# A change to a kernel

A Trainium2 kernel in raw Bass. Each change is traced through the code before it is run; then its result is given, and at the end why.

## The inputs

From the reference program:

~~~python
D_MODEL = 1024
BATCH = 1
SEQ = 256
DEPTH = 2
DEC_BATCH = 1
DEC_SEQ = 64
PAST_LEN = 512
CHUNK = 64
N_EVEN = (DEPTH + 1) // 2
N_ODD = DEPTH // 2
EPS = 1e-6
A_HEADS = 8
A_HEAD_DIM = 64
A_W = A_HEADS * A_HEAD_DIM
IDX_HEADS = 4
IDX_DIM = 64
TOPK_MAX = 256
Q_BLOCK = 64
N_BUCKETS = 32
MAX_DISTANCE = 128
B_HEADS = 4
B_KEY_DIM = 64
B_VAL_DIM = 128
B_KW = B_HEADS * B_KEY_DIM
B_VW = B_HEADS * B_VAL_DIM
B_GATE_RANK = 16
B_GATE_TAU = 16.0
C_HEADS = 8
C_HEAD_DIM = 128
C_W = C_HEADS * C_HEAD_DIM
CONV_WIDTH = 4
CONV_CH = 3 * C_W
D_FF = 2816
EVEN_SIZES = (A_W, A_W, A_W, IDX_HEADS * IDX_DIM, IDX_DIM, IDX_HEADS, B_KW, B_KW, B_VW, B_VW, B_GATE_RANK)
EVEN_IN = 3 * A_W + IDX_HEADS * IDX_DIM + IDX_DIM + IDX_HEADS + 2 * B_KW + 2 * B_VW + B_GATE_RANK
ODD_SIZES = (CONV_CH, C_W, C_HEADS, C_HEADS)
ODD_IN = CONV_CH + C_W + 2 * C_HEADS
kernel_name = 'streaming_dsa_gla_gdn_macaron_step'
~~~

The reference program's inputs, by name, type and shape:

~~~text
x_prompt: float32 [1, 256, 1024]
x_sample: float32 [1, 64, 1024]
cache_attn_k: float32 [1, 1, 512, 8, 64]
cache_attn_v: float32 [1, 1, 512, 8, 64]
cache_idx_k: float32 [1, 1, 512, 64]
state_gla: float32 [1, 1, 4, 64, 128]
state_delta: float32 [1, 1, 8, 128, 128]
state_conv: float32 [1, 1, 3, 3072]
ffn_norm: float32 [2, 2, 1024]
ffn_w_gate: float32 [2, 2, 1024, 2816]
ffn_w_up: float32 [2, 2, 1024, 2816]
ffn_w_down: float32 [2, 2, 2816, 1024]
mix_norm: float32 [2, 1024]
ev_w_in: float32 [1, 1024, 3412]
ev_q_norm: float32 [1, 64]
ev_k_norm: float32 [1, 64]
rel_bias: float32 [32, 8]
ev_gate_w2: float32 [1, 16, 256]
ev_gate_b2: float32 [1, 256]
ev_gla_norm: float32 [1, 128]
ev_w_out: float32 [1, 1024, 1024]
od_w_in: float32 [1, 1024, 4112]
od_conv_w: float32 [1, 4, 3072]
od_a_log: float32 [1, 8]
od_dt_bias: float32 [1, 8]
od_norm: float32 [1, 128]
od_w_out: float32 [1, 1024, 1024]
~~~

## The kernel

This version passes the check below. Parts that the changes do not touch are left out, as marked.

~~~python
from contextlib import ExitStack
import concourse.bass as bass
from concourse import mybir
ALU = mybir.AluOpType
ACT = mybir.ActivationFunctionType
F32 = mybir.dt.float32
F32R = mybir.dt.float32r
AX = mybir.AxisListType.X
P = 128
D = 1024
KT = D // P
TP, TS = 256, 64
T = TP + TS
# ... lines 14 to 16 left out
NCH = T // CH
# ... lines 18 to 20 left out
EPS = 1e-6
# ... lines 22 to 25 left out
A_H, A_D, A_PAIRS = 8, 64, 4
# ... lines 27 to 31 left out
C_H, C_D, C_PAIRS = 8, 128, 4
N_BUCKETS, MAX_DIST = 32, 128
# ... lines 34 to 46 left out
N_EV = 2 * len(EV_LOADS)
OD_TILES = list(range(8, 16)) + list(range(0, 8)) + list(range(16, 32))
N_OD = len(OD_TILES)
GU_FFN = [0, 22 + 14, 22 + 14 + 22, 22 + 14 + 22 + 22 + 16]
GU_EV = 22
# ... lines 52 to 57 stand in the diff
def bucket_runs():
    def bucket(rel):
        n, half = abs(rel), N_BUCKETS // 2
        exact = half // 2
        if n >= exact:
            j = max(j for j in range(half - exact + 1) if n ** exact >= exact ** exact * (MAX_DIST // exact) ** j)
            n = min(half - 1, exact + j)
        return n + (half if rel > 0 else 0)
# ... lines 66 to 73 left out
def build(nc, I, O):
    with ExitStack() as ctx:
# ... lines 76 to 79 left out
        PS = ctx.enter_context(nc.psum_tensor("PS", [P, 8 * 512], F32))
# ... lines 81 to 93 left out
        xT, _ = place("xT", KT, T)
# ... lines 95 to 102 left out
        rs, _ = place("rs", 1280)
# ... lines 104 to 110 left out
        def bank(b, n=512, at=0):
            return PS[:, b * 512 + at:b * 512 + at + n]
        def banks(b, m, n):
            return PS[:, b * 512:(b + m) * 512].rearrange("p (a c) -> p a c", a=m)[:, :, 0:n]
        def view(t, at, *dims):
            n = 1
            for d in dims:
                n *= d
            flat = t[:, at:at + n]
            if len(dims) == 1:
                return flat
            names = "abcd"[:len(dims)]
            return flat.rearrange(f"p ({' '.join(names)}) -> p {' '.join(names)}",
                                  **{n_: d for n_, d in zip(names, dims)})
        act = view(RA, 0, FT, T)
        squares = view(RA, 0, KT, T)
# ... lines 127 to 142 left out
        square = view(RB, n, T); n += T
# ... lines 144 to 193 left out
        Dm = view(RB, n, NCH, C_PAIRS, P); n += 2560
# ... lines 195 to 200 left out
        colG = view(RB, n, 2, NCH, C_PAIRS); n += 40
        egc = view(RB, n, NCH, C_PAIRS); n += 20
        ncol = view(RB, n, NCH, C_PAIRS); n += 20
        bhalf = view(RB, n, NCH, C_PAIRS); n += 20
        klc = view(RB, n, NCH, C_PAIRS); n += 20
# ... lines 206 to 209 left out
        cv = view(RB, n, 3, C_PAIRS, NCH, P); n += 24 * T
# ... lines 211 to 213 left out
        uT = view(RB, n, NCH, C_PAIRS, P); n += 2560
        At = view(RB, n, NCH, C_PAIRS, P); n += 2560
        Kl = view(RB, n, NCH, C_PAIRS, P); n += 2560
        lm_at = n
        Lm = view(RB, n, NCH, C_PAIRS, P); n += 2560
        Vb = Lm
        assert n <= high_at, n
        tT = view(RA, 0, NCH, C_PAIRS, P)
        yT = view(RA, 2560, NCH, C_PAIRS, P)
        vnew = view(RA, 5120, C_PAIRS, 2, P)
        Rr = view(RA, 6144, C_PAIRS, P)
# ... lines 225 to 236 left out
        tanh_g = view(rs, 0, 2, T)
        gated = view(rs, 640, 2, T)
# ... lines 239 to 263 left out
        sq_done, total_ready, norm_sum, norm_recip, norm_rstd, h_ready = (sem(s) for s in (
            "sq_done", "total_ready", "norm_sum", "norm_recip", "norm_rstd", "h_ready"))
        consts = sem("consts")
        params_in, x_in, caches_in, small_in, out_sem = (sem(s) for s in (
            "params_in", "x_in", "caches_in", "small_in", "out_sem"))
# ... lines 269 to 314 left out
                if DN_FFN[f] <= n < DN_FFN[f] + KT:
                    return lo_done, halves_before(f, FT + n - DN_FFN[f] + 1)
            return dn_done, n + 1
        X_FFN = [0, 16, 24, 40]
        X_EV, X_OD = 8, 32
# ... lines 320 to 326 stand in the diff
        s = {k: sem("ev_" + k) for k in names.split()}
        names = ("evac ab_in ab_pe conv th silu zero_v masks g1 g2 g_rows col_pe cols_ready row_pe "
                 "row_used dexp sq sum recip rstd kq_ready kk_pe kk_used kt_evac vt_pe "
                 "vt_evac t1 u1_pe u1_evac bm y_pe y_evac t_pe u_pe t_upd u_upd cs_pe cs_evac eg qe ks_pe r_ready "
                 "vn_pe vn_evac o_pe s_pe s_upd osq osum orecip orstd osp zt og states ds_in gexp spread")
# ... lines 332 to 334 left out
        def _(sp):
            def load_gu(n):
                if n >= 2:
                    sp.wait_ge(*gu_free(n - 2))
                for dst, src in gu_source(n):
                    sp.dma_start(dst, src).then_inc(gu_loaded[n % 2], 16)
            def load_dn(n):
                if n >= 2:
                    sp.wait_ge(*dn_free(n - 2))
                dst, src = dn_source(n)
                sp.dma_start(dst, src).then_inc(dn_loaded[n % 2], 16)
            def ffn(f, following):
                wg, wu = ffn_w(I["ffn_w_gate"], f), ffn_w(I["ffn_w_up"], f)
                with sp.Fori(1, FT // 2) as i:
                    for slot in range(2):
                        sp.wait_ge(lo_done, halves_before(f, slot - 1) + 4 * i)
                        for j, w in enumerate((wg, wu)):
                            dst = gu[:, slot, j * 1024:(j + 1) * 1024].rearrange("p (k c) -> p k c", k=KT)
                            sp.dma_start(dst, w[:, :, bass.ds(256 * i + P * slot, P)]).then_inc(gu_loaded[slot], 16)
# ... lines 354 to 359 left out
                with sp.Fori(1, KT // 2) as i:
                    for slot in range(2):
                        sp.wait_ge(lo_done, halves_before(f, FT + slot - 1) + 4 * i)
                        sp.dma_start(dn[:, slot, :].rearrange("p (k c) -> p k c", k=FT),
                                     wd[:, :, bass.ds(256 * i + P * slot, P)]).then_inc(dn_loaded[slot], 16)
# ... lines 365 to 370 stand in the diff
            sp.dma_start(ipn, I["cache_idx_k"][0, 0].rearrange("(t p) d -> p t d", p=P)).then_inc(caches_in, 16)
            sp.dma_start(Sg5,
                         I["state_gla"][0, 0].rearrange("(a b) d e -> a (b d) e", b=2).rearrange("a q e -> q a e")).then_inc(caches_in, 16)
            sp.dma_start(w2[0:B_RANK, :], I["ev_gate_w2"][0]).then_inc(caches_in, 16)
            ffn(0, GU_EV)
# ... lines 376 to 379 left out
            sp.wait_ge(gu_done, GU_EV + len(EV_LOADS))
# ... lines 381 to 385 left out
            sp.wait_ge(x_upd, X_FFN[1] + 2)
            sp.wait_ge(out_sem, 16 * 8)
            sp.dma_start(Sd[:, 1, :, :], I["state_delta"][0, 0].rearrange("h d e -> d h e")).then_inc(o["ds_in"], 16)
            ffn(2, GU_OD)
            sp.wait_ge(x_upd, X_OD + 2)
            for at, c0, width in ((0, 4 * D, 16), (16, 4 * D, 16), (32, 4 * D + C_H, C_H)):
                sp.dma_start(wab[:, :, at:at + width],
# ... lines 393 to 397 left out
            sp.wait_ge(gu_done, GU_OD + 16)
# ... lines 399 to 404 left out
        def _(pe):
            mm, tr = pe.matmul, pe.transpose
            def prologue():
                pe.wait_ge(consts, 1)
                pe.wait_ge(x_in, 32)
                for i in range(3):
                    rows = P if i < 2 else TS
                    for half in range(2):
                        for k in range(4):
                            ins = tr(bank(2 * i + half)[:, k * P:k * P + rows],
                                     xnat[0:rows, i, (4 * half + k) * P:(4 * half + k + 1) * P], ident[0:rows, 0:rows])
                        ins.then_inc(pro_pe, 1)
                pe.wait_ge(params_in, 16 * 11)
                tr(bank(6)[:, 0:54], rs[0:54, 0:P], ident[0:54, 0:54])
                tr(bank(6)[:, 54:150], rs[0:96, P:2 * P], ident[0:96, 0:96])
                tr(bank(6)[:, 150:222], rs[0:72, 2 * P:3 * P], ident[0:72, 0:72]).then_inc(pro_pe, 1)
            def norm(r):
                if r == 0:
                    pe.wait_ge(pro_evac, 7)
                    for k in range(KT):
                        if k % 2 == 0:
                            pe.wait_ge(sq_done, k // 2 + 1)
                        ins = mm(bank(6, T), ones[:, :], squares[:, k, :], start=(k == 0), stop=(k == KT - 1))
# ... lines 428 to 495 left out
            def even():
# ... lines 497 to 507 left out
                for l in range(len(EV_LOADS)):
# ... lines 509 to 514 left out
                        combine_x()
                    if l == 6:
                        raw_scores_y()
                    if l == 7:
                        combine_y()
# ... lines 520 to 527 stand in the diff
                attention()
                pe.wait_ge(s["ob_ready"], 4)
                pe.wait_ge(s["pv_evac"], 5)
                project_out(DN_EV, X_EV)
            def key_token_rows():
# ... lines 533 to 549 left out
            def combine_x():
                pe.wait_ge(s["raw_used"], 1)
                pe.wait_ge(s["dwi_ready"], 1)
# ... lines 553 to 561 left out
            def combine_y():
                pe.wait_ge(s["raw_used"], 2)
                pe.wait_ge(s["comb_used"], 1)
                weigh(4, bank(7)[CH:P, :], lambda p: rYS[:, p, 0:512])
                weigh(4, bank(4)[CH:P, 0:64], lambda p: rYS[:, p, 512:NK_S])
                weigh(1, bank(4)[0:CH, 128:256], lambda p: rY1[:, p, :], s["comb"])
            def head_sums(squared, free, n_free, done):
                pe.wait_ge(free, n_free)
                for p in range(4):
                    pe.wait_ge(squared, p + 1)
# ... lines 572 to 578 stand in the diff
            def token_rows():
                pe.wait_ge(s["ev_evac"], N_EV)
                pe.wait_ge(s["k_ready"], 4)
                pe.wait_ge(s["gate_used"], 1)
                for name, first, src, done in (("v", 0, T_V, s["vtr"]), ("k", 4, T_K, s["ktr"])):
# ... lines 584 to 589 left out
            def gla():
                pe.wait_ge(s["q_ready"], 8)
# ... lines 592 to 687 left out
                scores(4)
                turn(4)
                values(4)
            def odd():
                for l in range(16):
# ... lines 693 to 712 stand in the diff
                value_rows((4,))
                recurrence()
                pe.wait_ge(o["og"], NCH)
                project_out(DN_OD, X_OD)
            def gates():
# ... lines 718 to 730 left out
            def gate_rows(half):
                if half == 0:
                    pe.wait_ge(o["cols_ready"], 1)
                else:
                    pe.wait_ge(o["row_used"], 1)
                    pe.wait_ge(o["eg"], 1)
                for h in range(4):
                    ins = mm(bank(4 + h, T), ident[0:C_H, 4 * half + h:4 * half + h + 1].to_broadcast([C_H, P]),
                             growv(2)[0:C_H, :], start=True, stop=True)
# ... lines 740 to 747 stand in the diff
                             start=True, stop=True)
# ... lines 749 to 755 stand in the diff
                             ident[:, :], start=True, stop=True)
                ins.then_inc(o["spread"], 1)
            def kview(p, c):
                return cv[:, 1, p, c, :]
            def qview(p, c):
                return cv[:, 0, p, c, :]
            def key_products():
                pe.wait_ge(o["kq_ready"], 4)
                for c in range(NCH):
# ... lines 765 to 767 left out
                    for p in range(C_PAIRS):
# ... lines 769 to 772 left out
            def first_inverse():
                for c in range(NCH):
                    pe.wait_ge(o["t1"], c + 1)
                    if c == 0:
                        pe.wait_ge(o["kt_evac"], NCH)
                    else:
                        pe.wait_ge(o["u1_evac"], c)
                    for p in range(C_PAIRS):
                        ins = tr(bank(7)[:, p * P:(p + 1) * P], tT[:, c, p, :], ident[:, :])
                    ins.then_inc(o["u1_pe"], 1)
            def double_inverse(level):
                def y(c):
# ... lines 785 to 790 left out
                    for p in range(C_PAIRS):
                        ins = mm(bank(4 + m % 2)[:, p * P:(p + 1) * P], Dm[:, c, p, :], uT[:, c, p, :], start=True, stop=True)
                    ins.then_inc(o["y_pe"], 1)
                def tu(c):
# ... lines 795 to 798 left out
                    if level < 4:
                        if m:
                            pe.wait_ge(o["t_upd"], m)
                        for p in range(C_PAIRS):
# ... lines 803 to 806 left out
                    for p in range(C_PAIRS):
                        ins = mm(bank(7)[:, p * P:(p + 1) * P], tT[:, c, p, :], yT[:, c, p, :], start=True, stop=True)
                    ins.then_inc(o["u_pe"], 1)
                if level == 0:
                    pe.wait_ge(o["u1_evac"], NCH)
# ... lines 812 to 817 left out
            def value_rows(chunks):
                for c in chunks:
# ... lines 820 to 824 left out
                    for p in range(C_PAIRS):
                        ins = tr(bank(c % 4)[:, p * P:(p + 1) * P], cv[:, 2, p, c, :], ident[:, :])
                    ins.then_inc(o["vt_pe"], 1)
            def out_sums(n_):
                pe.wait_ge(o["osq"], n_ + 1)
                for p in range(C_PAIRS):
# ... lines 831 to 833 left out
            def out_rstd(n_):
# ... lines 835 to 837 left out
                for p in range(C_PAIRS):
# ... lines 839 to 841 left out
            def recurrence():
                pe.wait_ge(o["u_upd"], 5 * NCH)
                pe.wait_ge(o["vt_evac"], NCH)
                pe.wait_ge(o["qe"], C_PAIRS)
# ... lines 846 to 848 left out
                for n_, c in enumerate(CHUNK_ORDER):
# ... lines 850 to 854 left out
                    for p in range(C_PAIRS):
# ... lines 856 to 863 left out
                    for p in range(C_PAIRS):
                        ins = mm(bank(1)[:, p * P:(p + 1) * P], uT[:, c, p, :], Rr[:, p, :], start=True, stop=True)
# ... lines 866 to 869 left out
                    for p in range(C_PAIRS):
# ... lines 871 to 877 left out
                    for p in range(C_PAIRS):
# ... lines 879 to 895 left out
            def epilogue():
                pe.wait_ge(x_upd, X_FFN[3] + 2 + KT)
                for i in range(3):
                    rows = P if i < 2 else TS
                    for half in range(2):
                        for k in range(4):
                            ins = tr(bank(2 * i + half)[0:rows, k * P:(k + 1) * P],
                                     xT[:, 4 * half + k, i * P:i * P + rows], ident[:, :])
# ... lines 904 to 914 left out
        def _(sc):
            act_ = sc.activation
            steps = [0]
            def link(ins):
                steps[0] += 1
                ins.then_inc(act_step, 1)
                sc.wait_ge(act_step, steps[0])
            def copy(out, in_, scale=1.0):
                return act_(out, in_, ACT.Copy, scale=scale)
            def prologue():
# ... lines 925 to 930 left out
                for r0, r1, at, src in rows:
                    sc.dma_start(rs[r0:r1, at:at + P], src).then_inc(params_in, 16)
                for row, name in ((C_QN, "ev_q_norm"), (C_KN, "ev_k_norm")):
                    for par in range(2):
                        sc.dma_start(rs[row:row + 1, par * A_D:(par + 1) * A_D], I[name]).then_inc(params_in, 16)
# ... lines 936 to 939 left out
                for i in range(3):
                    n_ = P if i < 2 else TS
                    for half in range(2):
                        sc.wait_ge(pro_pe, 2 * i + half + 1)
                        copy(xT[:, 4 * half:4 * half + 4, i * P:i * P + n_],
                             bank(2 * i + half).rearrange("p (k c) -> p k c", k=4)[:, :, 0:n_]).then_inc(pro_evac, 1)
                sc.wait_ge(pro_pe, 7)
                copy(cols[:, 0:222], bank(6, 222)).then_inc(pro_evac, 1)
            def root(r):
                sc.wait_ge(norm_recip, r + 1)
                act_(rstd, rstd, ACT.Sqrt).then_inc(norm_rstd, 1)
            def split_gate_up(f, slot, c, i):
# ... lines 952 to 965 left out
                for j in range(2):
                    copy(w_parts[:, slot, 0, j * 1024:(j + 1) * 1024], gu[:, slot, j * 1024:(j + 1) * 1024])\
                        .then_inc(hi_done, 1)
            def split_down(f, slot, m, i):
# ... lines 970 to 975 left out
                for j in range(2):
                    w = slice(j * FT * P // 2, (j + 1) * FT * P // 2)
                    copy(w_parts[:, slot, 0, w], dn[:, slot, w]).then_inc(hi_done, 1)
            def split_mix(n, t):
# ... lines 980 to 984 left out
                for half in range(2):
                    if t >= 2 and half == 0:
# ... lines 987 to 989 left out
                    copy(w_mix[:, j, 0, half * 512:(half + 1) * 512].rearrange("p (k c) -> p k c", k=4),
                         raw[:, 4 * half:4 * half + 4, :]).then_inc(mix_hi, 1)
            def h_high(r, h32):
                for k in range(KT):
                    sc.wait_ge(h_made, KT * (r // 3) + k + 1)
                    copy(h_hi[:, k, :], h32[:, k, :]).then_inc(h_hi_done, 1)
            def ffn(f, gain, x_base):
                def tanh(slot, c, i):
                    sc.wait_ge(scaled, FT * f + 1 + c + 2 * i)
# ... lines 999 to 1009 stand in the diff
                with sc.Fori(0, FT // 2 - 1) as i:
                    split_gate_up(f, 0, 2, i)
                    tanh(1, 1, i)
                    split_gate_up(f, 1, 3, i)
# ... lines 1014 to 1022 left out
            def even():
                split_mix(GU_EV, 0)
                split_mix(GU_EV, 1)
                for p in range(A_PAIRS):
                    sc.wait_ge(s["kct_pe"], p + 1)
                    copy(kcT[:, p, :], bank(p)).then_inc(s["kct_evac"], 1)
                sc.wait_ge(s["kct_pe"], 5)
                copy(kiT[0:IDX_D, TP:TP + PAST], bank(7)[0:IDX_D, :])
                copy(kiT[IDX_D:P, TP:TP + PAST], bank(7)[0:IDX_D, :]).then_inc(s["kct_evac"], 1)
                root(NORM_EV)
                h_high(NORM_EV, h32_even)
                for l, tiles in enumerate(EV_LOADS):
                    for j, done in ((0, gu_half), (1, gu_done)):
# ... lines 1036 to 1039 left out
                        if T_VB <= t < T_VB + 4:
                            dst = vbx[:, (t - T_VB) // 2, :, (t % 2) * CH:(t % 2 + 1) * CH]
                            copy(dst, bank(t % 4, T).rearrange("p (c t) -> p c t", t=CH)).then_inc(s["ev_evac"], 1)
                        else:
                            copy(pr[0:w, t, :], bank(t % 4, T)[0:w, :]).then_inc(s["ev_evac"], 1)
# ... lines 1045 to 1049 left out
                    if l == 5:
                        for p in range(4):
                            sc.wait_ge(s["ev_evac"], T_Q + p + 1)
                            act_(sqE[:, p, :], pr[:, T_Q + p, :], ACT.Square).then_inc(s["qsq"], 1)
# ... lines 1054 to 1059 left out
                    if l == 9:
                        sc.wait_ge(s["qsum"], 1)
                        for p in range(4):
                            act_(sqE[:, p, :], pr[:, T_K + p, :], ACT.Square).then_inc(s["ksq"], 1)
                        sc.wait_ge(s["qk_recip"], 1)
                        act_(rs[:, 0:4 * T], rs[:, 0:4 * T], ACT.Sqrt).then_inc(s["qk_rstd"], 1)
                    if l == 11:
                        sc.wait_ge(s["qk_recip"], 2)
                        act_(rs[:, 0:4 * T], rs[:, 0:4 * T], ACT.Sqrt).then_inc(s["qk_rstd"], 1)
                sc.wait_ge(s["g_neg"], 1)
                link(act_(gx2, gx2, ACT.Exp))
                act_(gx2, gx2, ACT.Ln, bias=1.0).then_inc(s["g_ln"], 1)
                for name, dst, first in (("v", vtok, 0), ("k", ktok, 4)):
                    for i in range(3):
                        n_ = P if i < 2 else TS
                        sc.wait_ge(s[name + "tr"], i + 1)
                        copy(dst[0:n_, i, :], bank(first + i)[0:n_, :]).then_inc(s[name + "tok_evac"], 1)
# ... lines 1077 to 1084 left out
                copy(vp, PS[:, 0:1280].rearrange("p (u e) -> p u e", e=P)).then_inc(s["vp_evac"], 1)
                sc.wait_ge(s["kl_pe"], 1)
                copy(kl_bd, PS[:, 1536:2816].rearrange("p (a c e) -> p a c e", a=2, e=P)).then_inc(s["kl_evac"], 1)
                sc.wait_ge(s["go_pe"], 1)
                for p in range(B_PAIRS):
                    copy(oT[:, 4 + 2 * p:6 + 2 * p, :].rearrange("p a (c t) -> p c a t", t=CH),
# ... lines 1091 to 1093 left out
                act_(sqE, oT[:, 4:8, :], ACT.Square).then_inc(s["gsq"], 1)
# ... lines 1095 to 1097 left out
                act_(rs[:, 0:4 * T], rs[:, 0:4 * T], ACT.Sqrt).then_inc(s["grstd"], 1)
# ... lines 1099 to 1104 left out
                def turned(b):
# ... lines 1106 to 1109 left out
                    for kt, bk in enumerate([[4], [5], [4, 5], [4, 5], [5, 6, 7, 0, 1]][b]):
                        w = min(P, nk - kt * P)
                        ins = copy(pT[0:w, pt_slot(b) + kt, :], bank(bk)[0:w, :])
# ... lines 1113 to 1124 left out
            def odd():
                def tile_out(t):
# ... lines 1127 to 1130 left out
                    if t < 24:
                        if t >= 4:
                            sc.wait_ge(o["conv"], t - 3)
                        copy(qp[:, t % 4, 3:259], bank(t % 4, TP))
                        copy(qp[:, t % 4, 262:326], bank(t % 4)[:, TP:T]).then_inc(o["evac"], 1)
                    else:
                        copy(zT[:, t - 24, :], bank(t % 4, T)).then_inc(o["evac"], 1)
# ... lines 1138 to 1142 left out
                def square(g):
                    sc.wait_ge(o["silu"], 4 * g + 4)
                    if g:
                        sc.wait_ge(o["sum"], g)
                    act_(sq4, group(g), ACT.Square).then_inc(o["sq"], 1)
                def root(g):
                    sc.wait_ge(o["recip"], g + 1)
                    act_(hcol[:, g, :], hcol[:, g, :], ACT.Sqrt).then_inc(o["rstd"], 1)
# ... lines 1151 to 1155 left out
                    link(act_(growv(1)[0:C_H, :], growv(1)[0:C_H, :], ACT.Exp))
                    act_(growv(1)[0:C_H, :], growv(1)[0:C_H, :], ACT.Ln, bias=1.0).then_inc(o["g2"], 1)
                for t in range(N_OD):
                    tile_out(t)
                    if t == 1:
# ... lines 1161 to 1204 stand in the diff
                        sc.wait_ge(o["y_pe"], m + 1)
                        if level:
                            sc.wait_ge(o["u_pe"], m - NCH + 1)
                        copy(yT[:, c, :, :], bank(4 + m % 2).rearrange("p (a c) -> p a c", a=4)).then_inc(o["y_evac"], 1)
                sc.wait_ge(o["bm"], 25)
                for c in range(NCH):
                    sc.wait_ge(o["vt_pe"], c + 1)
                    for p in range(C_PAIRS):
                        ins = copy(Vb[:, c, p, :], bank(c % 4)[:, p * P:(p + 1) * P], bhalf[:, c, p:p + 1])
# ... lines 1214 to 1219 left out
                for n_, c in enumerate(CHUNK_ORDER):
# ... lines 1221 to 1223 left out
                    for par in range(2):
                        h = slice(par * CH, (par + 1) * CH)
                        ins = copy(vnew[h, :, par, :], bank(1)[h, :].rearrange("p (a e) -> p a e", a=4))
# ... lines 1227 to 1231 left out
                    copy(oT[:, :, c * CH:(c + 1) * CH], bank(2).rearrange("p (h t) -> p h t", t=CH))
                    act_(sqO, bank(2), ACT.Square).then_inc(o["osq"], 1)
                root_out(NCH - 1)
                sc.wait_ge(o["cs_pe"], 1)
                copy(csr[0:6, 0:2048], PS[0:6, 0:2048])
                copy(csr[0:6, 2048:3072], PS[0:6, 3072:4096]).then_inc(o["cs_evac"], 1)
            def epilogue():
                for i in range(3):
                    n_ = P if i < 2 else TS
                    for half in range(2):
                        sc.wait_ge(pro_pe, 7 + 2 * i + half + 1)
                        copy(ytok[0:n_, i, half * 512:(half + 1) * 512], bank(2 * i + half)[0:n_, :])\
# ... lines 1244 to 1253 left out
            root(NORM_OD)
# ... lines 1255 to 1260 left out
        def _(ve):
            tt, ts, stt, cp = ve.tensor_tensor, ve.tensor_scalar, ve.scalar_tensor_tensor, ve.tensor_copy
            steps = [0]
            def link(ins):
                steps[0] += 1
                ins.then_inc(dve_step, 1)
                ve.wait_ge(dve_step, steps[0])
            def mean_square_recip(r):
                ve.wait_ge(norm_sum, r + 1)
                link(ts(rstd, bank(6, T), 1.0 / D, EPS, ALU.mult, ALU.add))
                ve.reciprocal(rstd, rstd).then_inc(norm_recip, 1)
                ve.wait_ge(norm_rstd, r + 1)
            def norm(r, gain, h32, h_lo_):
                mean_square_recip(r)
                for k in range(KT + 1):
                    if k < KT:
                        stt(h32[:, k, :], xT[:, k, :], cols[:, gain + k:gain + k + 1], rstd, ALU.mult, ALU.mult)\
# ... lines 1278 to 1282 left out
            def split(f, raw, slot, c, i):
                for j in range(2):
                    half = raw[:, slot, j * raw.shape[2] // 2:(j + 1) * raw.shape[2] // 2]
                    w = slice(j * raw.shape[2] // 2, (j + 1) * raw.shape[2] // 2)
                    ve.wait_ge(hi_done, halves_before(f, c) + 1 + j + 4 * i)
                    tt(w_parts[:, slot, 1, w], half, w_parts[:, slot, 0, w].bitcast(F32), ALU.subtract).then_inc(lo_done, 1)
            def ffn(f, gain):
                act_hi_32 = act_hi[:, :].bitcast(F32)
                mids = (2 * FT + KT) * f
                def activate(slot, c, i):
# ... lines 1293 to 1297 left out
                    stt(gated[:, slot, :], tanh_g[:, slot, :], 1.0, gated[:, slot, :], ALU.add, ALU.mult)\
# ... lines 1299 to 1307 left out
                def residual(slot, m, i):
# ... lines 1309 to 1312 left out
                    stt(xm, tanh_g[:, slot, :], 0.25, xm, ALU.mult, ALU.add).then_inc(x_upd, 1)
                xf = xT[:, :, :].rearrange("p k t -> p (k t)")
                for k in range(KT):
                    ve.wait_ge(h_hi_done, KT * NORM_FFN[f] + k + 1)
                    stt(h_lo[:, k, :], xT[:, k, :], cols[:, gain + k:gain + k + 1], h_hi[:, k, :].bitcast(F32),
# ... lines 1318 to 1338 left out
            def residual(base_dn):
                for m in range(KT):
                    ve.wait_ge((dn_half, dn_done)[m % 2], half_count(base_dn, m))
                    tt(xT[:, m, :], bank(4 + m % 2, T), xT[:, m, :], ALU.add).then_inc(x_upd, 1)
# ... lines 1343 to 1346 left out
            def even():
# ... lines 1348 to 1370 left out
                tt(dwi, istk.unsqueeze(1).to_broadcast([P, 10, CH]),
                   wcol.rearrange("p c a -> p (c a)").unsqueeze(2).to_broadcast([P, 10, CH]), ALU.mult)\
                    .then_inc(s["dwi_ready"], 1)
# ... lines 1374 to 1377 left out
                def penalty(pen, work):
                    ts(pen[0:CH, :], work, TAKEN, -BIG, ALU.not_equal, ALU.mult)
                    return ts(pen[CH:P, :], work, TAKEN, -BIG, ALU.not_equal, ALU.mult)
# ... lines 1381 to 1384 left out
                cp(workX[0:CH, 0:192], bank(7)[0:CH, 0:192]).then_inc(s["comb_used"], 1)
                ve.wait_ge(s["comb_used"], 1)
# ... lines 1387 to 1390 left out
                cp(workY[CH:P, 0:512], bank(7)[CH:P, :])
                cp(workY[CH:P, 512:NK_S], bank(4)[CH:P, 0:64])
                cp(workY[0:CH, 0:128], bank(4)[0:CH, 128:256]).then_inc(s["comb_used"], 1)
                ve.wait_ge(s["comb_used"], 2)
                take8(workY, TOP_P // 8)
# ... lines 1396 to 1402 stand in the diff
                take8(workY, left // 2)
                ve.wait_ge(s["qk_rstd"], 1)
                ve.wait_ge(s["zero"], 2)
                for p in range(A_PAIRS):
                    for par in range(2):
                        h = slice(par * A_D, (par + 1) * A_D)
                        ins = stt(qbd[h, :, p, par * CH:(par + 1) * CH],
                                  pr[h, T_Q + p, :].rearrange("p (c t) -> p c t", t=CH), cols[h, C_QN:C_QN + 1],
                                  rs[h, p * T:(p + 1) * T].rearrange("p (c t) -> p c t", t=CH), ALU.mult, ALU.mult)
                        ins.then_inc(s["q_ready"], 1)
                ve.wait_ge(s["q_ready"], 8)
                head_rstd(s["ksum"], 2)
                take8(workY, left - left // 2)
                link(penalty(penS, workY[CH:P, :]))
                ve.wait_ge(s["qk_rstd"], 2)
                for p in range(A_PAIRS):
                    stt(pr[:, T_K + p, :], pr[:, T_K + p, :], cols[:, C_KN:C_KN + 1], rs[:, p * T:(p + 1) * T],
                        ALU.mult, ALU.mult).then_inc(s["k_ready"], 1)
                ve.wait_ge(s["gate_pe"], 1)
                for j in range(2):
                    ins = ts(gx[:, j, :], bank(4 + j, T), cols[:, C_B2 + j:C_B2 + j + 1], None, ALU.add)
                ins.then_inc(s["gate_used"], 1)
                ve.wait_ge(s["gate_used"], 1)
                stt(gx2, gx, -1.0, gx, ALU.mult, ALU.min).then_inc(s["g_neg"], 1)
                ve.wait_ge(s["g_ln"], 1)
                link(stt(gx, gx, 0.0, gx2, ALU.min, ALU.subtract))
                for p in range(B_PAIRS):
                    for c in range(NCH):
                        w = slice(c * CH, (c + 1) * CH)
                        ins = ve.tensor_tensor_scan(gB[:, p, w], ones[:, 0:CH], gx[:, p, w], 0.0, ALU.mult, ALU.add)
# ... lines 1433 to 1460 left out
                for c in (4, 0, 1, 2, 3):
                    src, dst = (5, 6) if c == 4 else (c, c + 1)
                    for p in range(B_PAIRS):
                        u = p * NCH + c
                        ins = stt(Sg(dst)[:, p, :], Sg(src)[:, p, :], es[:, p, c:c + 1], PS[:, u * P:(u + 1) * P],
                                  ALU.mult, ALU.add)
# ... lines 1467 to 1470 left out
                link(ts(view(rs, 0, 4, T), banks(0, 4, T), 1.0 / B_V, EPS, ALU.mult, ALU.add))
                ve.reciprocal(rs[:, 0:4 * T], rs[:, 0:4 * T]).then_inc(s["grecip"], 1)
# ... lines 1473 to 1475 left out
                stt(th, th, 1.0, pr[:, T_RB:T_RB + 4, :].rearrange("p a b -> p (a b)"), ALU.add, ALU.mult)
                link(stt(oT[:, 4:8, :], oT[:, 4:8, :], cols[:, C_GLA:C_GLA + 1], view(rs, 0, 4, T), ALU.mult, ALU.mult))
# ... lines 1478 to 1480 left out
                def logits(b):
# ... lines 1482 to 1488 left out
                    if b < 4:
# ... lines 1490 to 1492 left out
                        ins = stt(L, src, A_D ** -0.5, biasT[:, :, k0:NK_S], ALU.mult, ALU.add)
                    else:
                        nk = NK_S
                        stt(L[:, :, 0:512], PS[:, 0:2048].rearrange("p (a c) -> p a c", a=4), A_D ** -0.5,
                            biasT[:, :, 0:512], ALU.mult, ALU.add)
                        ins = stt(L[:, :, 512:NK_S], bank(4, 256).rearrange("p (a c) -> p a c", a=4), A_D ** -0.5,
                                  biasT[:, :, 512:NK_S], ALU.mult, ALU.add)
                    ins.then_inc(s["l_done"], 1)
                    ve.wait_ge(s["l_done"], b + 1)
                    if b:
                        pen = (None, pen1, pen2, pen3, penS)[b]
                        link(tt(L, L, pen.unsqueeze(1).to_broadcast([P, A_PAIRS, nk]), ALU.add))
                    link(ve.tensor_reduce(mx[:, b, 0, :], L, AX, ALU.max))
                    ts(mx[:, b, 1, :], mx[:, b, 0, :], -1.0, None, ALU.mult).then_inc(s["nmx"], 1)
# ... lines 1507 to 1512 left out
                def heads_out(b):
                    ve.wait_ge(s["pv_pe"], b + 1)
                    for par in range(2):
                        h = slice(par * A_D, (par + 1) * A_D)
# ... lines 1517 to 1538 left out
            def odd():
# ... lines 1540 to 1543 left out
                ts(g[3], bank(4, T)[32:32 + C_H, :], -80.0, -1.0, ALU.max, ALU.mult)
                link(ts(g[0], bank(4, T)[0:C_H, :], cols[0:C_H, 223:224], None, ALU.add))
                stt(g[1], g[0], -1.0, g[0], ALU.mult, ALU.min).then_inc(o["g1"], 1)
                ve.wait_ge(o["g2"], 1)
                link(ts(g[3], g[3], 1.0, None, ALU.add))
                ve.reciprocal(g[3], g[3])
                link(stt(g[0], g[0], 0.0, g[1], ALU.max, ALU.add))
                link(ts(g[0], g[0], cols[0:C_H, 224:225], -1.0, ALU.mult, ALU.mult))
                for c in range(NCH):
                    w = slice(c * CH, (c + 1) * CH)
                    ins = ve.tensor_tensor_scan(g[2][:, w], ones[0:C_H, 0:CH], g[0][:, w], 0.0, ALU.mult, ALU.add)
                ins.then_inc(o["g_rows"], 1)
                def conv(t):
# ... lines 1557 to 1563 left out
                    link(ts(c_, buf[:, 0:323], cols[:, C_CONV + tile_:C_CONV + tile_ + 1], None, ALU.mult))
                    for j in range(1, 4):
                        at = C_CONV + 24 * j + tile_
                        ins = stt(c_, buf[:, j:j + 323], cols[:, at:at + 1], c_, ALU.mult, ALU.add)
# ... lines 1568 to 1570 left out
                def silu(t):
# ... lines 1572 to 1574 left out
                    for c0, c1, at in ((0, 4, 0), (4, 5, TP + 3)):
                        ins = stt(dst[:, c0:c1, :], th2[:, t % 2, at:at + CH * (c1 - c0)].rearrange("p (c t) -> p c t", t=CH),
                                  1.0, cring[:, t % 4, at:at + CH * (c1 - c0)].rearrange("p (c t) -> p c t", t=CH),
                                  ALU.add, ALU.mult)
                    ins.then_inc(o["silu"], 1)
                def columns():
                    ve.wait_ge(o["col_pe"], 1)
                    for par in range(2):
                        ins = cp(colG[par * CH:(par + 1) * CH, :, :, :].rearrange("p w c a -> p (w c) a"),
                                 bank(6, 80)[0:CH, :].rearrange("p (u h) -> p u h", h=8)[:, :, par:8:2])
                    ins.then_inc(o["cols_ready"], 1)
# ... lines 1586 to 1592 stand in the diff
                       banks(4, 4, T).rearrange("p h (c t) -> p h c t", t=CH)[:, :, :, CH - 1])
                    for pp in range(2):
                        p = 2 * half + pp
                        for c in range(NCH):
                            row = banks(4 + 2 * pp, 2, T)[:, :, c * CH:(c + 1) * CH]
                            for dst, mask in ((At, maskI), (Dm, maskS)):
                                ins = stt(dst[:, c, p, :].rearrange("p (a t) -> p a t", a=2), row, colG[:, 0, c, p:p + 1],
                                          mask.rearrange("p (a t) -> p a t", a=2), ALU.subtract, ALU.add)
                    if half == 1:
# ... lines 1602 to 1606 left out
                    ins.then_inc(o["row_used"], 1)
                def head_rstd(g_):
                    ve.wait_ge(o["sum"], g_ + 1)
                    link(ts(hcol[:, g_, :], bank(7)[:, 10 * g_:10 * g_ + 10], 0.25, EPS, ALU.mult, ALU.add))
                    ve.reciprocal(hcol[:, g_, :], hcol[:, g_, :]).then_inc(o["recip"], 1)
                def unit_heads(g_):
                    ve.wait_ge(o["spread"], g_ + 1)
                    scale = 0.5 if g_ < 2 else 0.5 * C_D ** -0.5
                    c_ = group(g_)
                    stt(c_, c_, scale, PS[:, 2048:2048 + 4 * T], ALU.mult, ALU.mult).then_inc(o["kq_ready"], 1)
                    ve.wait_ge(o["kq_ready"], g_ + 1)
                for t in range(24):
# ... lines 1619 to 1646 stand in the diff
                for c in range(NCH):
                    ve.wait_ge(o["kk_pe"], c + 1)
                    for p in range(C_PAIRS):
                        ins = stt(Lm[:, c, p, :], bank(4)[:, p * P:(p + 1) * P], colG[:, 1, c, p:p + 1], Dm[:, c, p, :],
                                  ALU.mult, ALU.mult)
# ... lines 1652 to 1654 left out
                ve.wait_ge(o["eg"], 2)
                for p in range(C_PAIRS):
                    c_ = cv[:, 0, p, :, :].rearrange("p c (a t) -> p c a t", a=2)
                    tt(c_, c_, expG[:, 2 * p:2 * p + 2, :].rearrange("p a (c t) -> p c a t", t=CH), ALU.mult)\
                        .then_inc(o["qe"], 1)
                for c in range(NCH):
                    ve.wait_ge(o["kk_used"], 2 * NCH)
                    link(tt(tT[:, c, :, :], Lm[:, c, :, :], lev[:, 0:1, :].to_broadcast([P, C_PAIRS, P]), ALU.mult))
                    tt(tT[:, c, :, :], ident[:, :].unsqueeze(1).to_broadcast([P, C_PAIRS, P]), tT[:, c, :, :],
                       ALU.subtract).then_inc(o["t1"], 1)
                for level in range(5):
                    for c in range(NCH):
                        m = level * NCH + c
                        ve.wait_ge(o["u_pe"], m + 1)
                        if level == 0:
                            ve.wait_ge(o["t1"], NCH)
                            ve.wait_ge(o["u1_evac"], NCH)
# ... lines 1672 to 1675 left out
                        tt(uT[:, c, :, :], uT[:, c, :, :], bank(7).rearrange("p (a c) -> p a c", a=4), ALU.subtract)\
                            .then_inc(o["u_upd"], 1)
                def out_norm(n_):
                    ve.wait_ge(o["osum"], n_ + 1)
                    link(ts(ocol[:, n_, :], bank(7)[:, 4 * n_:4 * n_ + 4], 1.0 / C_D, EPS, ALU.mult, ALU.add))
# ... lines 1681 to 1688 left out
                for n_, c in enumerate(CHUNK_ORDER):
# ... lines 1690 to 1693 left out
                    for p in range(C_PAIRS):
                        ins = stt(Rr[:, p, :], bank(0)[:, p * P:(p + 1) * P], ncol[:, c, p:p + 1], Vb[:, c, p, :],
                                  ALU.mult, ALU.add)
# ... lines 1697 to 1702 left out
                    for h in range(C_H):
                        ins = stt(state_after(c)[:, h, :], state_before(c)[:, h, :], es8[:, h, c:c + 1],
                                  bank(3 + h // 4)[:, (h % 4) * P:(h % 4 + 1) * P], ALU.mult, ALU.add)
                    ins.then_inc(o["s_upd"], 1)
                    if n_ == 0:
                        ve.wait_ge(o["zt"], 1)
                        link(stt(zth, zth, 1.0, zT, ALU.add, ALU.mult))
# ... lines 1710 to 1727 left out
        def _(po):
            steps = [0]
            def link(ins):
                steps[0] += 1
                ins.then_inc(pool_step, 1)
                po.wait_ge(pool_step, steps[0])
# ... lines 1734 to 1763 left out
            def squares_of(r, x_base):
                for k in range(KT):
                    po.wait_ge(x_upd, x_base - KT + k + 3)
                    if k:
                        link(po.tensor_tensor(square, xT[:, k, :], xT[:, k, :], ALU.mult))
                        ins = po.tensor_tensor(total, total, square, ALU.add)
                    else:
                        ins = po.tensor_tensor(total, xT[:, k, :], xT[:, k, :], ALU.mult)
# ... lines 1772 to 1774 left out
            def split_mix(n, t):
                j = t % 2
                raw = gu[:, n % 2, :].rearrange("p (k c) -> p k c", k=KT)[:, :, j * P:(j + 1) * P]
                for half in range(2):
                    w = slice(half * 512, (half + 1) * 512)
                    po.wait_ge(mix_hi, mix_halves(n) + 2 * j + half + 1)
                    po.tensor_tensor(w_mix[:, j, 1, w].rearrange("p (k c) -> p k c", k=4),
                                     raw[:, 4 * half:4 * half + 4, :],
# ... lines 1783 to 1837 left out
            for level in range(5):
                for c in range(NCH):
# ... lines 1840 to 1844 left out
                    po.tensor_tensor(Dm[:, c, :, :], Lm[:, c, :, :],
                                     lev[:, level + 1:level + 2, :].to_broadcast([P, C_PAIRS, P]), ALU.mult)\
# ... lines 1847 to 1879 left out
~~~

## The check

Each version is built for the chip and then run in the instruction-level simulator with its race detector on. The run must end, and the outputs must be finite and agree with the reference within bounds. A version can fail by a data race, a semaphore race, a deadlock, NaN or inf, wrong values, a read of memory that it has not written, or a refusal by the build. The simulator fills memory that was never written with NaN and refuses most reads of bytes that still belong to an earlier tile.

## Change 1, to the kernel above

~~~diff
--- before.py
+++ after.py
@@ -52,6 +52,7 @@
 GU_OD = 80
 DN_FFN = [0, 12, 20, 32]
 DN_EV, DN_OD = 8, 28
+SUMS_AFTER, RSTD_AFTER = (6, 7, 9, 10), (8, 9, 11, 12)
 CHUNK_ORDER = (0, 4, 1, 2, 3)
 N_GU = 118
 N_DN = 40
@@ -320,7 +321,7 @@
         NORM_FFN = [0, 2, 3, 5]
         NORM_EV, NORM_OD = 1, 4
         names = ("ev_evac kct_pe kct_evac kw_pe kw_evac idx_prep raw raw_used comb "
-                 "comb_used dwi_ready qsq ksq qsum ksum qk_recip qk_rstd q_ready k_ready gate_pe gate_used g_neg "
+                 "comb_used qk_read dwi_ready qsq ksq qsum ksum qk_recip qk_rstd q_ready k_ready gate_pe gate_used g_neg "
                  "g_ln g_args g_exps bds_ready zero ktr ktok_evac vtr vtok_evac ga_pe abd_ready vp_pe vp_evac "
                  "kl_pe kl_evac su_pe sg_ready go_pe go_evac gsq gsum grecip grstd sil_t ob_ready qk_pe l_done nmx "
                  "exps_done p_ready pt_pe pt_evac pv_pe pv_evac bias_out bias_in")
@@ -365,6 +366,7 @@
             sp.dma_start(xnat[:, 0:2, :], I["x_prompt"][0].rearrange("(i p) d -> p i d", p=P)).then_inc(x_in, 16)
             sp.dma_start(xnat[0:TS, 2, :], I["x_sample"][0]).then_inc(x_in, 16)
             load_gu(0)
+            sp.wait_ge(params_in, 16 * 11)
             load_gu(1)
             sp.dma_start(kcn, I["cache_attn_k"][0, 0].rearrange("(t p) h d -> p t (h d)", p=P)).then_inc(caches_in, 16)
             sp.dma_start(vcache, I["cache_attn_v"][0, 0].rearrange("(t p) h d -> p t (h d)", p=P)).then_inc(caches_in, 16)
@@ -520,8 +522,8 @@
                     if l == 8:
                         head_sums(s["qsq"], s["comb_used"], 2, s["qsum"])
                     if l == 9:
-                        head_sums(s["ksq"], s["qk_recip"], 1, s["ksum"])
-                    if l == 10:
+                        head_sums(s["ksq"], s["qk_read"], 1, s["ksum"])
+                    if l == 12:
                         gate()
                 token_rows()
                 gla()
@@ -572,7 +574,7 @@
                     ins = mm(bank(4 + p, T), halves[:, :], sqE[:, p, :], start=True, stop=True)
                 ins.then_inc(done, 1)
             def gate():
-                pe.wait_ge(s["qk_recip"], 2)
+                pe.wait_ge(s["qk_read"], 2)
                 for j in range(2):
                     ins = mm(bank(4 + j, T), w2[0:B_RANK, j * P:(j + 1) * P], pr[0:B_RANK, T_AB, :], start=True, stop=True)
                 ins.then_inc(s["gate_pe"], 1)
@@ -693,20 +695,19 @@
                     project_in(GU_OD + l, 2 * l, h_lo_odd, o["evac"])
                     if l == 0:
                         gates()
-                    if l == 1:
+                    if l == 2:
                         gate_columns()
-                    if l == 2:
+                    if l == 3:
                         gate_rows(0)
-                    if l == 3:
+                    if l == 5:
                         gate_rows(1)
-                    if l in (5, 6, 8, 9):
-                        key_sums((5, 6, 8, 9).index(l))
-                    if l in (7, 8, 10, 11):
-                        key_rstd((7, 8, 10, 11).index(l))
-                    if l == 12:
+                    if l in SUMS_AFTER:
+                        key_sums(SUMS_AFTER.index(l))
+                    if l in RSTD_AFTER:
+                        key_rstd(RSTD_AFTER.index(l))
+                    if l == 13:
                         key_products()
-                    if l == 14:
-                        first_inverse()
+                first_inverse()
                 value_rows(range(4))
                 for level in range(5):
                     double_inverse(level)
@@ -740,8 +741,7 @@
                 ins.then_inc(o["row_pe"], 1)
             def key_sums(g):
                 if g == 0:
-                    pe.wait_ge(o["row_used"], 2)
-                    pe.wait_ge(o["eg"], 2)
+                    pe.wait_ge(o["cols_ready"], 1)
                 pe.wait_ge(o["sq"], g + 1)
                 for u in range(10):
                     ins = mm(bank(7)[:, 10 * g + u:10 * g + u + 1], sq4[:, u * P:(u + 1) * P], ones[:, 0:1],
@@ -749,7 +749,10 @@
                 ins.then_inc(o["sum"], 1)
             def key_rstd(g):
                 pe.wait_ge(o["rstd"], g + 1)
-                if g:
+                if g == 0:
+                    pe.wait_ge(o["row_used"], 2)
+                    pe.wait_ge(o["eg"], 2)
+                else:
                     pe.wait_ge(o["kq_ready"], g)
                 for u in range(10):
                     ins = mm(PS[:, 2048 + u * P:2048 + (u + 1) * P], hcol[:, g, u:u + 1].to_broadcast([P, P]),
@@ -999,11 +1002,12 @@
                     act_(tanh_g[:, slot, :], gated[:, slot, :], ACT.Tanh, scale=0.5).then_inc(tanh_done, 1)
                 if f == 0:
                     sc.wait_ge(pro_evac, 7)
-                    for j in range(4):
-                        act_(squares[:, 2 * j:2 * j + 2, :], xT[:, 2 * j:2 * j + 2, :], ACT.Square).then_inc(sq_done, 1)
                 sc.wait_ge(x_upd, x_base + 2)
                 for k in range(KT):
                     copy(h_hi[:, k, :], xT[:, k, :], cols[:, gain + k:gain + k + 1]).then_inc(h_hi_done, 1)
+                if f == 0:
+                    for j in range(4):
+                        act_(squares[:, 2 * j:2 * j + 2, :], xT[:, 2 * j:2 * j + 2, :], ACT.Square).then_inc(sq_done, 1)
                 split_gate_up(f, 1, 1, 0)
                 root(NORM_FFN[f])
                 tanh(0, 0, 0)
@@ -1161,44 +1165,33 @@
                         gates()
                     if t and t <= 24:
                         silu_tanh(t - 1)
-                    if t == 3:
+                    if t == 6:
                         sc.wait_ge(o["cols_ready"], 1)
                         act_(egc, colG[:, 0, :, :], ACT.Exp).then_inc(o["gexp"], 1)
-                    if t in (6, 8):
-                        half = t // 2 - 3
+                    if t in (8, 12):
+                        half = t // 4 - 2
                         sc.wait_ge(o["row_pe"], half + 1)
                         act_(expG[:, 4 * half:4 * half + 4, :], banks(4, 4, T), ACT.Exp).then_inc(o["eg"], 1)
-                    if t == 9:
+                    if t == 14:
                         sc.wait_ge(o["row_used"], 2)
                         act_(es8, gl, ACT.Exp)
                         act_(klc, klc, ACT.Exp)
                         act_(Dm, Dm, ACT.Exp, scale=-1.0)
                         act_(At, At, ACT.Exp).then_inc(o["dexp"], 1)
-                    if t == 11:
-                        square(0)
-                    if t == 13:
-                        root(0)
-                        square(1)
-                    if t == 15:
-                        root(1)
-                    if t == 17:
-                        square(2)
-                    if t == 19:
-                        root(2)
-                        square(3)
-                    if t == 21:
-                        root(3)
-                    if t == 25:
+                    if t in (9, 14, 16, 20):
+                        square((9, 14, 16, 20).index(t))
+                    if t in (15, 17, 21, 23):
+                        root((15, 17, 21, 23).index(t))
+                    if t == 28:
                         for c in range(NCH):
                             sc.wait_ge(o["kk_pe"], c + 1)
                             for p in range(C_PAIRS):
                                 ins = copy(Kl[:, c, p, :], bank(6)[:, p * P:(p + 1) * P], klc[:, c, p:p + 1])
                             ins.then_inc(o["kt_evac"], 1)
-                    if t == 29:
-                        sc.wait_ge(o["qe"], C_PAIRS)
-                        for c in range(NCH):
-                            sc.wait_ge(o["u1_pe"], c + 1)
-                            copy(uT[:, c, :, :], bank(7).rearrange("p (a c) -> p a c", a=4)).then_inc(o["u1_evac"], 1)
+                sc.wait_ge(o["qe"], C_PAIRS)
+                for c in range(NCH):
+                    sc.wait_ge(o["u1_pe"], c + 1)
+                    copy(uT[:, c, :, :], bank(7).rearrange("p (a c) -> p a c", a=4)).then_inc(o["u1_evac"], 1)
                 for level in range(5):
                     for c in range(NCH):
                         m = level * NCH + c
@@ -1396,7 +1389,8 @@
                 penalty(pen1, workY[0:CH, 0:128])
                 def head_rstd(summed, n_):
                     ve.wait_ge(summed, 1)
-                    link(ts(view(rs, 0, 4, T), banks(4, 4, T), 1.0 / A_D, EPS, ALU.mult, ALU.add))
+                    ts(view(rs, 0, 4, T), banks(4, 4, T), 1.0 / A_D, EPS, ALU.mult, ALU.add).then_inc(s["qk_read"], 1)
+                    ve.wait_ge(s["qk_read"], n_)
                     ve.reciprocal(rs[:, 0:4 * T], rs[:, 0:4 * T]).then_inc(s["qk_recip"], 1)
                 left = TOP_S // 8 - TOP_P // 8
                 head_rstd(s["qsum"], 1)
@@ -1586,7 +1580,7 @@
                     ve.wait_ge(o["cols_ready"], 1)
                     ts(bhalf, colG[:, 1, :, :], 0.5, None, ALU.mult)
                 def differences(half):
-                    ve.wait_ge(o["row_pe"], half + 1)
+                    ve.wait_ge(o["eg"], half + 1)
                     if half == 0:
                         ve.wait_ge(o["masks"], 1)
                     cp(gl[:, 4 * half:4 * half + 4, :],
@@ -1619,28 +1613,18 @@
                     conv(t)
                     if t:
                         silu(t - 1)
-                    if t == 2:
+                    if t == 5:
                         columns()
-                    if t == 4:
+                    if t == 8:
                         differences(0)
-                    if t == 6:
+                    if t == 12:
                         differences(1)
-                    if t == 12:
-                        head_rstd(0)
-                    if t == 14:
-                        head_rstd(1)
-                    if t == 16:
-                        unit_heads(0)
-                    if t == 18:
-                        unit_heads(1)
-                        head_rstd(2)
-                    if t == 20:
-                        head_rstd(3)
-                    if t == 22:
-                        unit_heads(2)
-                    if t == 23:
-                        unit_heads(3)
+                    if t in (14, 16, 20, 22):
+                        head_rstd((14, 16, 20, 22).index(t))
+                    if t in (18, 20, 23):
+                        unit_heads((18, 20, 23).index(t))
                 silu(23)
+                unit_heads(3)
                 ve.wait_ge(o["gexp"], 1)
                 stt(ncol, egc, -1.0, colG[:, 1, :, :], ALU.mult, ALU.mult)
                 ve.wait_ge(o["dexp"], 1)
~~~

### Trace

1. The diff, in order.
 - Constants: `SUMS_AFTER`, `RSTD_AFTER`.
 - New semaphore `qk_read`.
 - SP: `wait_ge(params_in, 16 * 11)` before `load_gu(1)`.
 - PE even: the `ksq` sums wait on `qk_read` 1, and `gate()` moves from l 10 to l 12 and waits on `qk_read` 2 (banks 4 to 7).
 - PE odd: `gate_columns` 1→2, `gate_rows` 2,3→3,5, sums 5,6,8,9→6,7,9,10, rstd 7,8,10,11→8,9,11,12, `key_products` 12→13, `first_inverse` to after the loop.
 - `key_sums(0)` loses `row_used` 2 and `eg` 2 and gains `cols_ready` 1 (bank 7). `key_rstd(0)` gains the two lost waits (banks 4 to 6).
 - ACT ffn: `squares` come after `h_hi`.
 - ACT odd: stages move to t 6, 8/12, 14, 9/14/16/20, 15/17/21/23 and 28. The `uT` copies move to after the loop.
 - DVE even: `link` in `head_rstd` becomes `qk_read`.
 - DVE odd: `differences` waits on `eg` instead of `row_pe`. Stages move to t 5, 8, 12 and later.

2. SP's new wait. Could it block its own cause? The `params_in` DMAs are issued by ACT's prologue; the printed issues stand before its `pro_pe` waits. The target 176 is the one PE's prologue uses. SP has already issued `load_gu(0)` and both `x_in` loads, so PE's transposes do not need the delayed load. Some issuing lines are left out, but the count agrees with PE's. No cycle shows.

3. `qk_read` in even. `ts(...).then_inc(s["qk_read"], 1)` then `wait_ge(s["qk_read"], n_)`. The calls pass n_ = 1 and 2, so the reciprocal reads `rs` only after the `ts` completes, as `link` ensured. PE's sums for k rewrite banks 4 to 7 after `qk_read` 1, the completion of the only printed reader of the q sums. `gate()` at l 12 needs `qk_read` 2, which DVE reaches after `ksum` from PE l 9 and `qk_rstd` 1 from ACT l 9. ACT's l 11 square root waits on `qk_recip` 2, needing nothing from PE l 12. DVE reaches `gate_pe` after `qk_rstd` 2, with no cycle.

4. `squares` after `h_hi` for f 0. `h_hi` still waits on `x_upd` 2 as it did. `squares` read `xT` behind the retained `wait_ge(pro_evac, 7)`. PE consumes each pair behind `sq_done, k // 2 + 1`, and `root(0)` still follows. PE's ffn order is left out; no cycle shows from the printed part.

5. `differences` waits on `eg` half+1. ACT's exponential itself waits on `row_pe, half + 1`, so PE's writes stay ordered before DVE's reads transitively. This also separates ACT's and DVE's reads of banks 4 to 7. The Trainium skill's page on PSUM says even two readers on one bank and quadrant collide, so this line is a real protection.

6. `key_sums(0)` after l 6. It writes `bank(7)[:, 0:10]`. Who else uses those columns? `gate_rows(1)` runs after l 5 and writes `bank(4 + h, T)` for h 0..3, so h 3 fills bank 7 columns 0 to 319. Its readers are ACT's `banks(4, 4, T)` into `expG` at t 12 (`eg` 2) and DVE's `differences(1)`, at t 12 (`row_used` 2).

7. Which wait holds `key_sums(0)` behind those readers? `cols_ready` 1 is set at DVE t 5, too early. `sq` 1 comes from ACT `square(0)` at t 9, which needs only `silu` 4. ACT's program has half 0's exponential at t 8, the square at t 9, and half 1's exponential at t 12. So `sq` 1 is signalled before the half 1 read is issued.

8. Could `project_in` close it? At l 6 it makes tiles 12 and 13 into banks 0 and 1; reuse of those banks needs tiles 8 and 9 evacuated, i.e. `evac` 10 at ACT t 9. The lines inside `project_in` are left out, but that ring asks no more. In the other direction, ACT at t 12 needs tile 12 and `row_pe` 2, both before `key_sums(0)` on PE, so it does not wait for it either. The write of bank 7 columns 0:10 and ACT's read of them are unordered; so are DVE's reads in `differences(1)`, which wait on `eg` 2. The old waits `row_used` 2 and `eg` 2 gave that order. Moving them to `key_rstd(0)` covers banks 4 to 6 but comes two loads after the bank 7 write. If the write lands first, head 7's row values for columns 0 to 9 are replaced too.

9. Later sums. `key_sums(1)` after l 7 waits on `sq` 2, which ACT signals at t 14 after its own `row_used` 2 wait, so it is safe. Sums 2 and 3 follow. For the chain: `recip` 1 at DVE 14, root at ACT 15, rstd after l 8, `kq_ready` 1 at DVE 18, needed after l 9 (tiles 18, 19). DVE's conv 18 has tile 18, so this closes. `kq_ready` 2 at DVE 20 precedes rstd 2 after l 11, and `kq_ready` 3 at DVE 23 precedes rstd 3 after l 12.

10. `key_products` after l 13 (tiles 26, 27). ACT copies every chunk's result from the same `bank(6)`, now at t 28, after `tile_out(28)`, whose tile PE makes at l 14. If PE's chunk 1 waits for chunk 0's `kt_evac`, PE and ACT block each other. Before, l 12 gave tiles up to 25 and the copies stood at t 25. The wait lines (765 to 767) are left out; a single bank for five chunks calls for such a wait, so a hang is likely, though later in the program than step 8.

11. `first_inverse` and the `uT` copies both move behind their loops. Both keep `t1`, `kt_evac`, `u1_pe`, `u1_evac` and `qe`. PE's `value_rows` follows and nothing loops back.

12. Ranking. The bank 7 conflict of steps 6 to 8 rests on printed lines and holds on every schedule as a missing order, and is met around l 6. The possible hang of step 10 comes at l 13 and rests partly on left-out lines. The forecast is a data race on PSUM bank 7 between PE's `key_sums(0)` and the readers of `gate_rows(1)`.

Verdict before the run: it fails with a data race (chance of passing: 4 in 100).

### Result

The version failed with a data race.

~~~text
PsumBankConflict: PSUM bank conflict (core 0): PE WRITE(PS) and the earlier Activation READ(PS) both use PSUM bank 7, partitions 0-31, and nothing orders them: the earlier instruction is Activation instruction #550 and engine PE is only synchronized with Activation instructions through #541.
Prior Instruction I-6538 : ACT Activation wait:S[od_row_pe]>=2 out=[dt.float32@RB_54_set+12824:[[29300, 128], [1, 1280]]] in=[dt.float32@PS_set+2048:[[4096, 128], [512, 4], [1, 320]], 0, 1, 0] func=ActivationFunctionType.Exp  update:S[od_eg]++1
Current Instruction I-3675 :  PE Matmult wait:S[od_sq]>=1 out=[dt.float32@PS_set+3584:[[4096, 128], [1, 1]]] in=[dt.float32@ones_56_set:[[128, 128], [1, 1]], dt.float32@RA_53_set+1292:[[7040, 128], [1, 128]]] start_tensor_calc=True stop_tensor_calc=True tile_size=(128, 128) tile_position=(0, 0) 
~~~

## Trying a fix

Steps 6 to 8 found it: PE's `key_sums(0)` write, released by `od_sq` 1, against Activation's bank 7 read #550. Also mended: `sq` no longer implies `recip`, leaving `head_rstd`'s bank 7 reads unordered against later sums; step 10's likely hang, since `bank(6)` is copied only at t 28.

~~~diff
--- before.py
+++ after.py
@@ -742,5 +742,8 @@
             def key_sums(g):
                 if g == 0:
-                    pe.wait_ge(o["cols_ready"], 1)
+                    pe.wait_ge(o["row_used"], 2)
+                    pe.wait_ge(o["eg"], 2)
+                else:
+                    pe.wait_ge(o["recip"], g)
                 pe.wait_ge(o["sq"], g + 1)
                 for u in range(10):
@@ -1183,5 +1186,5 @@
                     if t in (15, 17, 21, 23):
                         root((15, 17, 21, 23).index(t))
-                    if t == 28:
+                    if t == 27:
                         for c in range(NCH):
                             sc.wait_ge(o["kk_pe"], c + 1)
~~~

`row_used` 2 and `eg` 2 arrive at t 12, whose tile PE makes at l 6, so no cycle. `recip` 1, 2, 3 arrive at DVE 14, 16, 20, with tiles from l 7, 8, 10, ahead of sums 1, 2, 3. At t 27 ACT needs only l 13's tile before copying `bank(6)`. The risk left is a buffer shared with `sq4` or another order in left-out lines that the moved stages broke; a pass is likely. Chance of passing: 82 in 100.

The patched version passed the check.

The pass confirms that the three changes together leave no conflict that the check sees. It proves no hunk alone, and it was not run on a chip. The patch cures the fault. `eg` 2 is more than needed, since `differences(1)` waits on it before `row_used` 2. The patch takes back one part of the change, since both waits stand in `key_sums(0)` again. They also remain in `key_rstd(0)`, where both are now needless. The t 27 hunk rests partly on left-out lines.

## Why change 1 failed

The rule is that accesses by two different engines to one PSUM bank and quadrant have to be ordered one way or the other, as the Trainium skill's PSUM page asks. Here the PE write also has to come after the reads, because they need the values that it replaces. The message reports one such pair without an order. Before the change `row_used` 2 and `eg` 2 stood ahead of this write.

The same rule covers the later sums. There `root(g - 1)`, which waits on `recip` g, used to precede `square(g)` in ACT's program, so `sq` g + 1 also told PE that DVE had read bank 7.

On a chip the results could be wrong. That page gives an error and wrong data for a colliding read, and the matmul could also overwrite head 7's columns before they are read.

The trace in hindsight. Steps 6 to 8 decided it, with the message's pair and cause.

Step 9 goes wrong at "so it is safe" and "Sums 2 and 3 follow". `square(1)` at t 14 now precedes `root(0)` at t 15, so `sq` 2 does not imply `recip` 1. `key_sums(1)` may write bank 7 while `head_rstd(0)` reads it. Sums 2 and 3 likewise lack `recip` 2 and 3. Before the change, `root(0)` preceded `square(1)` at t 13. The patched version adds `pe.wait_ge(o["recip"], g)`. The run stopped at the first conflict, so this second one was not reported.

Step 10 rested on left-out lines, and its hang was not run. The patched version copies at t 27, whose tile l 13 makes. Steps 2, 4 and 8 also leaned partly on left-out lines.

To carry over. When stages sharing a PSUM bank are rescheduled and a wait moves to a later stage, check every access to that bank that the wait used to precede and no longer does against each access by another engine. Also check orders that came only from one engine's program order, such as a root standing before the next square.
